# A change to a kernel

A Trainium2 kernel in raw Bass. Each change is traced through the code before it is run; then its result is given, and at the end why.

## The inputs

From the reference program:

~~~python
D_MODEL = 1024
BATCH = 1
SEQ = 256
DEPTH = 1
HEAD_DIM = 64
BLOCK = 128
N_META = 16
META_PAD = BLOCK - N_META
WINDOW = 128
ROPE_THETA = 10000.0
RMS_EPS = 1e-6
NEG_INF = -1e30
SWA_Q_HEADS = 16
SWA_KV_HEADS = 4
SWA_GROUP = SWA_Q_HEADS // SWA_KV_HEADS
SWA_WIDTH = SWA_Q_HEADS * HEAD_DIM
DIFF_HEADS = 8
DIFF_V_DIM = 2 * HEAD_DIM
DIFF_WIDTH = DIFF_HEADS * DIFF_V_DIM
D_FF = ((8 * D_MODEL // 3 + 255) // 256) * 256
QA_COLS = SWA_Q_HEADS * HEAD_DIM
KA_COLS = SWA_KV_HEADS * HEAD_DIM
VA_COLS = SWA_KV_HEADS * HEAD_DIM
QB_COLS = DIFF_HEADS * 2 * HEAD_DIM
KB_COLS = DIFF_HEADS * 2 * HEAD_DIM
VB_COLS = DIFF_WIDTH
GATE_COLS = 2 * D_MODEL
IN_COLS = QA_COLS + KA_COLS + VA_COLS + QB_COLS + KB_COLS + VB_COLS + GATE_COLS
DN_HEADS = 4
DN_DK = 128
DN_DV = 128
CONV_K = 4
CHUNK = 64
DSA_HEADS = 8
DSA_DH = 64
Q_RANK = 256
KV_RANK = 128
IDX_HEADS = 8
IDX_DIM = 64
TOPK_MAX = 256
Q_BLOCK = 128
NUM_BUCKETS = 32
MAX_DISTANCE = 128
MEM_LEN = 256
X_HEADS = 4
def setup_inputs(seed=0):
    out = dict(first_inputs(seed))
    for name, value in second_inputs(seed + 1).items():
        if name != "x":
            out[name + "_2"] = value
    return out
def setup_inputs(seed=0):
    import zlib
    import numpy as np
    out = dict(_drawn_inputs(seed))
    spreads = {}
    factors = {'attn_sink': 8.0,
     'lambda_k2': 5.773,
     'post_ffn_gain': 3.562,
     'g_mix_2': 3.544,
     'dn_norm_g_2': 8.0,
     'q_norm_g_2': 5.053,
     'kv_norm_g_2': 8.0,
     'kidx_ln_g_2': 5.594,
     'kidx_ln_b_2': 8.0,
     'g_xattn_2': 8.0,
     'g_mem_2': 8.0,
     'g_ffn_2': 6.349,
     'g_final_2': 2.798}
    for name, (base, spread) in spreads.items():
        noise = np.random.default_rng([zlib.crc32(name.encode()), seed]).standard_normal(out[name].shape)
        drawn = base * np.exp(spread * noise) if base else spread * noise
        out[name] = __import__('jax').numpy.asarray(drawn.astype(out[name].dtype))
    for name, factor in factors.items():
        out[name] = (out[name] * factor).astype(out[name].dtype)
    return out
~~~

## The kernel

This version passes the check below. Parts that the changes do not touch are left out, as marked.

~~~python
from contextlib import ExitStack
import numpy as np
import concourse.bass as bass
from concourse import mybir
F32 = mybir.dt.float32
F32R = mybir.dt.float32r
ALU = mybir.AluOpType
ACT = mybir.ActivationFunctionType
AX = mybir.AxisListType.X
MUL, ADD, SUB, MAX = ALU.mult, ALU.add, ALU.subtract, ALU.max
NEG = -1e30
NR, NM = 256, 16
# ... lines 13 to 23 left out
CB = {}
PC = {}
def spans(table, items):
    at = 0
    for name, n in items:
        table[name] = (at, n)
# ... lines 30 to 37 stand in the diff
def constants():
    p = np.arange(128)
    a = np.zeros((128, NCA), np.float32)
    b = np.zeros((128, NCB), np.float32)
    def put(arr, table, name, v):
        at, n = table[name]
        v = np.asarray(v, np.float32).reshape(v.shape[0], -1)
        arr[:v.shape[0], at:at + v.shape[1]] = v
# ... lines 46 to 53 left out
    band = np.zeros((128, 2, NT))
    for t in range(2):
        band[:, t, :NR] = np.where(abs(p[:, None] + 128 * t - np.arange(NR)[None]) <= 128, 0, NEG)
    put(a, CA, "band", band)
    i, j = p[:, None], p[None, :]
    same = i // 64 == j // 64
    put(b, CB, "tri", (i <= j) & same)
# ... lines 61 to 69 stand in the diff
    put(b, CB, "causal", causal)
    d = np.maximum(255 - np.arange(384), 0)
    ratio = np.log(np.maximum(d, 16).astype(np.float32) / np.float32(16)) / np.float32(np.log(8.0))
    large = 16 + (ratio * np.float32(16)).astype(np.int32)
    bucket = np.where(d < 16, d, np.minimum(large, 31))
    put(b, CB, "onehot", np.arange(32)[:, None] == bucket[None, ::-1])
# ... lines 76 to 78 left out
        self.sem, self.now, self.by, self.n, self.at, self.part = sem, now, by, 0, {}, {}
# ... lines 80 to 84 left out
class Lane:
    def __init__(self, e, counting):
        self.e, self.counting, self.seen = e, counting, {}
    def wait_ge(self, signal, *key):
        n = (signal.at.get(key[0], 1) if self.counting else signal.at[key[0]]) if key else signal.n
        if self.seen.get(signal, 0) < n:
            self.e.wait_ge(signal.sem, n)
            self.seen[signal] = n
# ... lines 93 to 99 left out
    return min(banks, key=lambda b: max([signal.part.get(k, 0) for signal, k in b.freed], default=-1))
# ... lines 101 to 112 left out
    live, at, gens = [], lag, list(gens)
# ... lines 114 to 193 left out
    def unit(token, name, form, at, n=256):
# ... lines 195 to 200 left out
    def crossed(form, units, first=0, then=()):
        i0, then = len(order), iter(then)
        for _, name, at in units:
# ... lines 204 to 231 left out
    def outs(name, first=((), ()), left=((), ()), right=((), ())):
# ... lines 233 to 330 left out
    at = []
    for (kind, h), first in zip(HEADS, STARTS):
# ... lines 333 to 420 left out
def program(nc, A, out):
    with ExitStack() as ctx:
# ... lines 423 to 433 left out
        SC, R2 = alias("SC", 4096, [("R2h", [128, 8, 256]), ("R2l", [128, 8, 256])])
        SD, R3b = alias("SD", 4096, [("R3bh", [128, 8, 256]), ("R3bl", [128, 8, 256])])
        SA, R3a = alias("SA", 4096, [("R3ah", [128, 8, 256]), ("R3al", [128, 8, 256])])
        X = sb("X", [128, 2, 1024])
        ca = sb("ca", [128, NCA - 128])
        pc = sb("pc", [128, NPC])
        F = sb("F", [128, 11264])
# ... lines 441 to 447 left out
        def signal(name, by=1):
            signals.append(Signal(ctx.enter_context(nc.semaphore(name)), now, by))
            return signals[-1]
# ... lines 451 to 461 left out
        rope_act, rope_dve, rope_pool = [signal("rope_" + n) for n in ("act", "dve", "pool")]
        val_pe, val_act, val_dve = [signal("val_" + n) for n in ("pe", "act", "dve")]
        swap_act, gate_act = signal("swap_act"), signal("gate_act")
        head_pe, head_act, head_dve, head_pool = [signal("head_" + n) for n in ("pe", "act", "dve", "pool")]
        merge_act, merge_dve, merge_pool = [signal("merge_" + n) for n in ("act", "dve", "pool")]
        post_act, post_dve, post_pool = [signal("post_" + n) for n in ("act", "dve", "pool")]
        mem_act = signal("mem_act")
# ... lines 469 to 475 stand in the diff
        cross_pe, cross_act, cross_dve = [signal("cross_" + n) for n in ("pe", "act", "dve")]
        fin_act, fin_dve, fin_pool = [signal("fin_" + n) for n in ("act", "dve", "pool")]
        pools = {"all": banks, "gemm": banks[0:3], "head": banks[3:8], "big": banks[0:2], "small": banks[2:8],
                 "four": banks[4:8]}
        pools.update((f"bank{i}", [b]) for i, b in enumerate(banks))
        held = {}
        def ps(*key):
            return held[key]
# ... lines 484 to 491 left out
        ident = ca[:, 0:128]
# ... lines 493 to 499 left out
        def rep(ap, n):
            return ap.unsqueeze(1).to_broadcast([ap.shape[0], n, ap.shape[1]])
# ... lines 502 to 540 left out
        turned = [ring[2 * i:2 * i + 2] for i in range(3)]
# ... lines 542 to 563 left out
        def cbf(name, k=0, n=None, rows=128):
            at = CB[name][0] + k
            return cb[0:rows, at:at + (n or CB[name][1])]
# ... lines 567 to 605 left out
        lam, nlam = lp[:, 5:6], lp[:, 6:7]
        hb = stat("hb", 16)
        subg = stat("subg", 1)
        def slot(ap):
# ... lines 610 to 630 stand in the diff
        cqT = SD[:, 0:512].rearrange("p (b n) -> p b n", b=2)
        ckT = SD[:, 512:768]
        ckN = SD[:, 768:1024].rearrange("p (t n) -> p t n", t=2)
        kiT = SD[:, 1024:1280]
# ... lines 635 to 645 left out
        onehot, rb = ta[0:32, 1152:1536], ta[0:32, 1536:1544]
# ... lines 647 to 658 left out
        def tensor(e, counting):
            p = Lane(e, counting)
            def claim(pool, key, *freed):
                b = next_bank(pools[pool])
                for signal_, k in b.freed:
                    p.wait_ge(signal_, k)
                b.freed = freed
                held[key] = b.t
                return b.t
            def tr(o, i):
                n = i.shape[0]
                return e.transpose(o, i, ident[0:n, 0:n])
# ... lines 671 to 738 left out
                        B = ps(s, "T", b - b % 2)
# ... lines 740 to 742 left out
                    B = ps(s, "T", b) if s in APART else claim(pool, (s, "T", b), (norm_dve, (s, "lo", b + 1)))
# ... lines 744 to 748 left out
            def first():
# ... lines 750 to 948 left out
            def four(t, o, f):
                for h in range(4):
                    m = f(o[:, 128 * h:128 * h + 128], t, h)
# ... lines 952 to 957 stand in the diff
                    p.wait_ge(delta_dve, "gg")
                    p.wait_ge(cb_in, 0)
                    mm(B[:, 0:8], cbf("tri"), gg)
                    mm(B[:, 8:16], cbf("same"), gg)
# ... lines 962 to 971 stand in the diff
                    for h in range(4):
                        p.wait_ge(conv_act, ("sq", 4 * k + h))
                        for t in range(2):
                            c = 64 * (4 * t + h)
                            m = mm(B[:, c:c + 64], XB[4 * k + h][:, 3 + 128 * t:131 + 128 * t], ones.to_broadcast([128, 64]))
                    m.then_inc(delta_pe(("ssq", k)))
                if name == "kn":
                    for t in range(2):
                        B = claim("small", ("kn", t), (delta_act, ("kd", t)))
                        four(t, B, lambda o, t, h: tr(o, KT[:, t, h, :])).then_inc(delta_pe(("kn", t)))
                if name == "v":
                    for b in range(8, 12):
                        p.wait_ge(conv_act, ("out", b))
                    for t in range(2):
                        B = claim("small", ("v", t), (delta_act, ("rv", t)))
                        four(t, B, lambda o, t, h: tr(o, CV[:, 8 + h, 128 * t:128 * t + 128])).then_inc(delta_pe(("v", t)))
# ... lines 988 to 1038 stand in the diff
                        B = claim("small", ("ws", k), (delta_dve, ("u", k)))
                        p.wait_ge(delta_dve, ("S", k - 1))
                        p.wait_ge(delta_dve, ("WT", t))
                        four(t, B, lambda o, t, h: mm(o[r], WT[:, t, h, r], S[:, h, :])).then_inc(delta_pe(("ws", k)))
                        B = claim("small", ("qs", k), (delta_act, ("o", k)))
                        four(t, B, lambda o, t, h: mm(o[r], QT[:, t, h, r], S[:, h, :])).then_inc(delta_pe(("qs", k)))
                        if k < 3:
                            p.wait_ge(delta_dve, ("u", k))
                    else:
                        p.wait_ge(delta_act, ("U", 0))
                    if k < 3:
                        B = claim("small", ("S", k), (delta_dve, ("S", k)))
                        p.wait_ge(delta_act, ("kd", 1))
# ... lines 1052 to 1060 stand in the diff
                    four(k, B, lambda o, t, h: tr(o, O1[:, t, h, :])).then_inc(delta_pe(("mix", k)))
            def dsa(name, k):
                if name == "vr":
                    B = claim("small", ("vr",), (dsa_dve, "vr"))
                    p.wait_ge(small_in, 0)
                    mm(B[0:8, 0:384], rb, onehot).then_inc(dsa_pe("vr"))
                if name == "pre1":
                    B = claim("small", ("cq",), (dsa_act, "cq"))
                    B2 = claim("small", ("ck",), (dsa_dve, "ck"))
# ... lines 1070 to 1095 left out
                if name == "index":
                    t, n = k // 2, TILES[k // 2][1]
                    for h in range(4 * (k % 2), 4 * (k % 2) + 4):
# ... lines 1099 to 1102 left out
                        mm(B[:, 0:n], QI[b0:b0 + 64, h // 2, 128 * t:128 * t + 128], kiT[b0:b0 + 64, 0:n]).then_inc(
                            dsa_pe(("rel", t, h)))
            def dsah(h, part):
                if part == 0 and h % 2 == 0:
                    p.wait_ge(dsa_act, ("qu", 2))
                    pair_ = [claim("small", ("qab", i), (dsa_act, ("qab", i))) for i in (h, h + 1)]
                    for i, B in zip((h, h + 1), pair_):
                        r = slice(64 * (i % 2), 64 * (i % 2) + 64)
                        mm(B[:, 0:256], wuk[r, h // 2, :], QU[r, h // 2, :]).then_inc(dsa_pe(("qab", i)))
                if part == 1:
# ... lines 1113 to 1116 left out
                    mm(B[:, 128:384], q[:, 128:256], ckT[:, :]).then_inc(dsa_pe(("ds", h)))
# ... lines 1118 to 1129 left out
                if part == 5 and h % 2:
                    B = claim("small", ("dm", h // 2), (dsa_dve, ("mix", h // 2)))
                    for i in (h - 1, h):
                        r0 = 64 * (i % 2)
                        p.wait_ge(dsa_act, ("ol", i))
                        mm(B[r0:r0 + 64, 0:256], wuv[:, i, :], OL[:, i % 4, :]).then_inc(dsa_pe(("dm", h // 2), ("wuv", i)))
# ... lines 1136 to 1171 left out
        def vector(e, counting):
# ... lines 1173 to 1183 left out
            def rows(s):
# ... lines 1185 to 1193 left out
                for c in range(2):
                    cs = slice(512 * c, 512 * c + 512)
# ... lines 1196 to 1199 left out
            def first():
# ... lines 1201 to 1206 left out
                for c, i in ((0, 0), (0, 1), (1, 0)):
                    cs = slice(512 * c, 512 * c + 512)
# ... lines 1209 to 1215 left out
                    stt(R1[1][:, b, 0:256], ps(s, "T", 2 * u)[:, b % 2 * 256:b % 2 * 256 + 256], GAIN[s](b),
                        f32(R1[0][:, b, 0:256]), MUL, SUB).then_inc(norm_dve((s, "lo", b)))
# ... lines 1218 to 1239 left out
                        stt(R[1][:, b + j, 0:256], ps(s, "T", b)[:, j * 256:(j + 1) * 256], gain(b + j),
                            f32(R[0][:, b + j, 0:256]), MUL, SUB).then_inc(norm_dve((s, "lo", b + j)))
# ... lines 1242 to 1433 left out
            def upu(f, j, part, i):
                if j in WIDE:
                    summed("u", f, j, part)
                if part:
# ... lines 1438 to 1448 left out
                    e.tensor_tensor(r[2], r[0][:, 512:1024].rearrange("p (b n) -> p b n", b=2), f32(r[1]), SUB).then_inc(
# ... lines 1450 to 1472 left out
            def delta(name, k):
# ... lines 1474 to 1486 left out
                if name == "gates2":
# ... lines 1488 to 1490 left out
                    for t in range(2):
                        stt(gg[:, 4 * t:4 * t + 4], tmp3[:, 4 * t:4 * t + 4], -1.0, ex[:, 0:4], MUL, MUL).then_inc(
                            delta_dve("gg"))
                if name == "cums0":
                    d.wait_ge(delta_pe, "cums")
                    e.tensor_copy(gc, ps("cums")[:, 0:32]).then_inc(delta_dve("gc"))
                    d.wait_ge(delta_dve, "gc")
                    ts(ngc, gc[:, 0:8], -1.0).then_inc(delta_dve("ngc"))
# ... lines 1499 to 1508 stand in the diff
                    if k:
                        ts(ssq, sums, 1e-6, None, ADD).then_inc(delta_dve(("ssq", 1)))
                        d.wait_ge(delta_dve, ("ssq", 1))
                        e.reciprocal(cs, ssq).then_inc(delta_dve("rec"))
                        d.wait_ge(delta_dve, "rec")
                        e.tensor_tensor(cs, cs, be, MUL).then_inc(delta_dve("cs"))
                        d.wait_ge(delta_dve, "cs")
                        d.wait_ge(delta_act, "edl")
                        e.tensor_tensor(edl, edl, cs, MUL).then_inc(delta_dve("edc"))
# ... lines 1518 to 1555 stand in the diff
                    t, r = k // 2, slice(64 * (k % 2), 64 * (k % 2) + 64)
                    if k:
                        d.wait_ge(delta_pe, ("ws", k))
                        u = U[r, t].rearrange("p h n -> p (h n)")
                        e.tensor_tensor(u, u, ps("ws", k)[r, :], SUB).then_inc(delta_dve(("u", k)))
                    else:
                        d.wait_ge(delta_pe, ("ssq", 0))
                        e.memset(O1[0:64, 0].rearrange("p h n -> p (h n)"), 0.0).then_inc(delta_dve("o0"))
# ... lines 1564 to 1569 stand in the diff
                            c = 8 * (k % 2) + 4 * t + h
# ... lines 1571 to 1576 stand in the diff
                if name == "rn_a":
                    k4 = slice(4 * k, 4 * k + 4)
                    d.wait_ge(delta_dve, ("o1", k))
                    for h in (2, 3):
                        ttr(SQ[:, k, h, :], O1[:, k, h, :], O1[:, k, h, :], 1.0, 0.0, MUL, ADD, so[:, 4 * k + h:4 * k + h + 1]).then_inc(
# ... lines 1582 to 1584 left out
                    stt(so[:, k4], so[:, k4], 4.0 / 128, epsq[:, k4], MUL, ADD).then_inc(delta_dve(("ms", k)))
                if name == "rn_z":
                    d.wait_ge(delta_pool, ("ro", k))
# ... lines 1588 to 1591 left out
                if name == "rn_b":
                    r = slice(128 * k, 128 * k + 128)
                    d.wait_ge(delta_act, ("mh", k))
                    stt(R3a[1][:, 0:4, r], ps("mix", k)[:, :].rearrange("p (h n) -> p h n", h=4), par("dn_norm"),
                        f32(R3a[0][:, 0:4, r]), MUL, SUB).then_inc(delta_dve(("mix", k)))
            def dsa(name, k):
# ... lines 1598 to 1600 left out
                if name == "pre0":
# ... lines 1602 to 1606 left out
                    for t in range(2):
                        ts(TL[:, t, 392:456], TL[:, t, 392:456], mn[:, t:t + 1], None, SUB).then_inc(dsa_dve("centred"))
# ... lines 1609 to 1628 left out
                if name == "index":
# ... lines 1630 to 1635 left out
                    for h in range(4 * (k % 2), 4 * (k % 2) + 4):
                        s = wix[:, 8 * t + h:8 * t + h + 1]
                        d.wait_ge(dsa_act, ("rel", t, h))
                        if h == 0:
                            stt(acc, rel[0][:, 0:n], s, cbf("causal", o, n), MUL, ADD).then_inc(dsa_dve(("acc", t, 0)))
# ... lines 1641 to 1650 left out
                if name == "bias":
                    d.wait_ge(dsa_dve, ("sc", 1))
                    ts(nmk, sc, MARK * 0.97, NEG, ALU.is_gt, MUL).then_inc(dsa_dve("nm0"))
                    d.wait_ge(dsa_dve, "nm0")
                    e.tensor_tensor(nmk, nmk, cbf("causal"), ADD).then_inc(dsa_dve("nm"))
            def dsah(h, part):
                er, mx = ers[h % 3], stat(("dsa", h % 3), 8)
                if part == 1:
                    d.wait_ge(dsa_pe, ("ds", h))
                    d.wait_ge(dsa_pool, ("bias", h))
# ... lines 1661 to 1713 left out
                    e.tensor_copy(PX[h % 2], ps("xt", h)[:, :]).then_inc(cross_dve(("pt", h)))
# ... lines 1715 to 1761 left out
        def scalar(e, counting):
            a = Lane(e, counting)
            def act(o, i, f=ACT.Copy, **kw):
                return e.activation(o, i, f, **kw)
# ... lines 1766 to 1770 left out
            def rows(s):
# ... lines 1772 to 1777 left out
                for c in range(2):
                    cs = slice(512 * c, 512 * c + 512)
                    a.wait_ge(norm_pool, (s, "rs", 1))
                    act(NORM[s][1][1][0:m, cs], v_[:, cs], scale=scale_of(s, 1)).then_inc(norm_act((s, "sc", c, 1)))
            def first():
# ... lines 1783 to 1791 left out
                    act(R1[0][:, b, 0:256], ps(s, "T", 2 * u)[:, b % 2 * 256:b % 2 * 256 + 256], scale=GAIN[s](b)).then_inc(
                        norm_act((s, "hi", b)))
# ... lines 1794 to 1806 left out
                        act(R[0][:, b + j, 0:256], ps(s, "T", b)[:, j * 256:(j + 1) * 256], scale=gain(b + j)).then_inc(
                            norm_act((s, "hi", b + j)))
# ... lines 1809 to 1853 left out
            def diff(h, part):
# ... lines 1855 to 1877 left out
                if part == "t":
# ... lines 1879 to 1881 left out
                    act(R3b[0][:, h, :], ps("O", x)[:, 256:512], scale=subg).then_inc(head_act(("oh", x)))
            def gate(u, j, i):
                if j:
# ... lines 1885 to 1887 left out
                    for k in range(2):
                        act(GA[:, 2 * u + k, :], ps("gate", u)[:, 256 * k:256 * k + 256], ACT.Tanh,
                            bias=hb[:, 2 * u + k:2 * u + k + 1], scale=0.5).then_inc(gate_act(u))
# ... lines 1891 to 1932 left out
            def conv(u, j, i):
# ... lines 1934 to 1937 left out
                act(CV[:, b, :], ps("conv", b)[:, 0:256], scale=par("conv", 4 * b + 3)).then_inc(conv_act(("in", b)))
# ... lines 1939 to 1944 left out
            def zg(u, part, i):
                if part and order[i][2][0]:
                    a.wait_ge(gemm, ("zg", u))
                    for t in range(2):
                        act(Z[:, t, :], ps("zg", u, t)[:, :], ACT.Tanh, scale=0.5).then_inc(zg_act(t))
            def delta(name, k):
                if name == "gates0":
                    a.wait_ge(tail_dve, 1)
                    act(thirds(be), TL[:, :, 0:4], ACT.Tanh, scale=0.5).then_inc(delta_act("be"))
                if name == "gates1":
                    a.wait_ge(delta_dve, "-|x|")
                    act(tmp3, tmp2, ACT.Exp).then_inc(delta_act("exp"))
                    act(ex[:, 0:4], par("a_log", 0, 4), ACT.Exp).then_inc(delta_act("a"))
# ... lines 1958 to 1960 left out
                if name == "cums1":
                    a.wait_ge(delta_dve, "gc")
                    act(eg, gc[:, 0:8], ACT.Exp).then_inc(delta_act("eg"))
                    act(last, gc[:, 16:32], ACT.Exp).then_inc(delta_act("last"))
# ... lines 1965 to 1981 stand in the diff
                    a.wait_ge(kv_out, 0)
                    for t in range(2):
                        a.wait_ge(delta_pe, ("kn", t))
                        for h in range(4):
                            k4 = 4 * t + h
                            act(RK[:, t, h, :], ps("kn", t)[:, 128 * h:128 * h + 128], scale=eg[:, k4:k4 + 1]).then_inc(
                                delta_act(("rk", t)))
                            act(KD[:, t, h, :], ps("kn", t)[:, 128 * h:128 * h + 128], scale=edl[:, k4:k4 + 1]).then_inc(
                                delta_act(("kd", t)))
                if name == "v":
                    a.wait_ge(delta_dve, "root")
                    for t in range(2):
                        a.wait_ge(delta_pe, ("v", t))
                        for h in range(4):
# ... lines 1996 to 2010 stand in the diff
                    t, r = k // 2, slice(64 * (k % 2), 64 * (k % 2) + 64)
                    a.wait_ge(delta_pe, ("qs", k))
                    a.wait_ge(delta_pe, ("ssq", 0))
                    for h in range(4):
                        act(O1[r, t, h, :], ps("qs", k)[r, 128 * h:128 * h + 128], scale=eg[r, 4 * t + h:4 * t + h + 1]).then_inc(
                            delta_act(("o", k)))
                if name == "rn_a":
                    a.wait_ge(delta_dve, ("o1", k))
                    for h in range(2):
                        act(SQ[:, k, h, :], O1[:, k, h, :], ACT.Square, accum_out=so[:, 4 * k + h:4 * k + h + 1]).then_inc(
                            delta_act(("so", k)))
                if name == "rn_b":
                    r = slice(128 * k, 128 * k + 128)
                    a.wait_ge(delta_pe, ("mix", k))
                    act(R3a[0][:, 0:4, r], ps("mix", k)[:, :].rearrange("p (h n) -> p h n", h=4), scale=par("dn_norm")).then_inc(
                        delta_act(("mh", k)))
            def dsa(name, k):
# ... lines 2028 to 2039 left out
                if name == "pre1":
                    a.wait_ge(gemm, ("mem", (1, 1)))
                    a.wait_ge(dsa_pe, "cq")
                    for b in range(2):
                        act(cqT[:, b, :], ps("cq")[:, 256 * b:256 * b + 256], scale=par("q_norm", b)).then_inc(dsa_act("cq"))
# ... lines 2045 to 2056 left out
            def dsah(h, part):
# ... lines 2058 to 2064 left out
                if part == 2:
                    a.wait_ge(dsa_dve, ("neg", h))
                    for t, (o, n) in enumerate(TILES):
                        act(er[:, o:o + n], er[:, o:o + n], ACT.Exp, bias=mx[:, 2 + t:3 + t], accum_out=mx[:, 4 + t:5 + t]).then_inc(
# ... lines 2069 to 2088 left out
            def cross(h, part):
                er, mx = EX[h % 2], stat(("x", h % 2), 8)
                if part == "x":
# ... lines 2092 to 2094 left out
                    for t in range(2):
                        act(er[:, 256 * t:256 * t + 256], ps("xs", h)[:, 256 * t:256 * t + 256], ACT.Exp, bias=mx[:, 2 + t:3 + t],
                            scale=row_scale("nxa")[:, t:t + 1], accum_out=mx[:, 4 + t:5 + t]).then_inc(
# ... lines 2098 to 2120 left out
            e.dma_start(pc[:, 0:8], A["params"][:, 0:8]).then_inc(mix_in(0), 16)
# ... lines 2122 to 2128 left out
        def gpsimd(e, counting):
# ... lines 2130 to 2138 left out
            def first():
# ... lines 2140 to 2171 left out
            def merge(u):
                for j in range(2):
                    pool.wait_ge(merge_act, (u, j))
                    e.tensor_tensor(R2[1][:, 2 * u + j, :], GS[:, u, 256 * j:256 * j + 256], f32(R2[0][:, 2 * u + j, :]),
                                    SUB).then_inc(merge_pool(("mg", 2 * u + j)))
# ... lines 2177 to 2187 left out
            def cbload():
                pool.wait_ge(post_dve, ("p2", 1))
                e.dma_start(cb, A["const_b"][:, 0:CB["onehot"][0]]).then_inc(cb_in(0), 16)
            def smallload():
                small_ = ((wuq, A["w_uq_2"].rearrange("a (k p) n -> p (a k) n", p=128)),
# ... lines 2193 to 2195 left out
                          (onehot, A["const_b"][0:32, CB["onehot"][0]:NCB]))
                pool.wait_ge(merge_dve, ("sum", 3))
                for o, i in small_:
                    e.dma_start(o, i).then_inc(small_in(0), 16)
            def kvout():
                pool.wait_ge(mem_act, (1, 1, 1))
# ... lines 2202 to 2207 stand in the diff
                if b in CONV_POOL:
                    pool.wait_ge(conv_act, ("in", b))
                    pool.wait_ge(conv_dve, "zc")
                    for k in range(3):
# ... lines 2212 to 2216 left out
            def delta(name, k):
                if name == "ssq" and k:
                    pool.wait_ge(delta_dve, ("ssq", 1))
                    power(rn, ssq).then_inc(delta_pool("rn"))
                if name == "rn_a":
                    k4 = slice(4 * k, 4 * k + 4)
                    pool.wait_ge(delta_dve, ("ms", k))
                    power(ro[:, k4], so[:, k4]).then_inc(delta_pool(("ro", k)))
# ... lines 2225 to 2235 left out
            def dsah(h, part):
                if part == 0:
# ... lines 2238 to 2242 left out
                    e.tensor_tensor(er[:, 0:128], BR[:, h, 127::-1], nmk[:, 0:128], ADD).then_inc(dsa_pool(("bias", h)))
                    e.tensor_tensor(er[:, 128:384], BR[:, h, ::-1], nmk[:, 128:384], ADD).then_inc(dsa_pool(("bias", h)))
# ... lines 2245 to 2359 left out
~~~

## The check

Each version is built for the chip and then run in the instruction-level simulator with its race detector on. The run must end, and the outputs must be finite and agree with the reference within bounds. A version can fail by a data race, a semaphore race, a deadlock, NaN or inf, wrong values, a read of memory that it has not written, or a refusal by the build. The simulator fills memory that was never written with NaN and refuses most reads of bytes that still belong to an earlier tile.

## Change 1, to the kernel above

~~~diff
--- before.py
+++ after.py
@@ -30,8 +30,8 @@
         at += n
     return at
 NCA = spans(CA, [("ident", 128), ("cos", NT), ("sin", NT), ("band", 2 * NT), ("eight", 128)])
-NCB = spans(CB, [("tri", 128), ("same", 128), ("sel0", 128), ("sel1", 128), ("mu", 128),
-                 ("lev", 768), ("causal", 384), ("onehot", 384)])
+NCB = spans(CB, [("tri", 128), ("same", 128), ("sel0", 128), ("sel1", 128), ("mu", 64), ("low", 64),
+                 ("one64", 64), ("lev", 384), ("causal", 384), ("onehot", 384)])
 NPC = spans(PC, [("pre_mix", 8), ("b_gate", 16), ("subln", 1), ("pre_ffn", 8), ("g_mix", 8), ("dn_norm", 1),
                  ("q_norm", 2), ("kv_norm", 1), ("g_xattn", 8), ("g_mem", 8), ("g_ffn", 8), ("ki_g", 1),
                  ("ki_b", 1), ("conv", 48), ("sink", 16), ("a_log", 4), ("dt_bias", 4), ("lam", 256)])
@@ -61,9 +61,14 @@
     put(b, CB, "same", same)
     put(b, CB, "sel0", (i < 64) & (j >= 0))
     put(b, CB, "sel1", (i >= 64) & (j >= 0))
-    put(b, CB, "mu", np.where((j >= i) & same, 0, NEG))
+    i, j = p[:, None] % 64, p[None, :64]
+    put(b, CB, "mu", np.where(j >= i, 0, NEG))
+    put(b, CB, "low", i <= j)
+    put(b, CB, "one64", i == j)
     lev = [(i // (2 * s) == j // (2 * s)) & (i % (2 * s) >= s) & (j % (2 * s) < s) for s in (1, 2, 4, 8, 16, 32)]
-    put(b, CB, "lev", np.concatenate([lev[0].T, *lev[1:]], 1))
+    turned = (j // 2 == i // 2) & (j % 2 >= 1) & (i % 2 < 1)
+    put(b, CB, "lev", np.concatenate([turned, *lev[1:]], 1))
+    i, j = p[:, None], p[None, :]
     causal = np.zeros((128, 384))
     causal[:, :128] = np.where(j <= i, 0, FAR)
     causal[:, 256:] = np.where(j <= i, 0, FAR)
@@ -469,7 +474,7 @@
         ffn_act, ffn_dve = signal("ffn_act"), signal("ffn_dve")
         tail_dve, zg_act, zg_dve = signal("tail_dve"), signal("zg_act"), signal("zg_dve")
         conv_act, conv_dve, conv_pool = [signal("conv_" + n) for n in ("act", "dve", "pool")]
-        delta_pe, delta_act, delta_dve, delta_pool = [signal("delta_" + n) for n in ("pe", "act", "dve", "pool")]
+        delta_pe, delta_pc, delta_act, delta_dve, delta_pool = [signal("delta_" + n) for n in ("pe", "pc", "act", "dve", "pool")]
         dsa_pe, dsa_act, dsa_dve, dsa_pool = [signal("dsa_" + n) for n in ("pe", "act", "dve", "pool")]
         add_act, add_dve, add_pool = [signal("add_" + n) for n in ("act", "dve", "pool")]
         query_act = signal("query_act")
@@ -610,21 +615,23 @@
             return ap.rearrange("p (t h n) -> p t h n", t=2, h=4)
         XF = F[:, 0:3072]
         CF = F[:, 3108:6180]
-        XT, SQ, O1 = [slot(XF[:, 1024 * i:1024 * (i + 1)]) for i in range(3)]
+        S1, SQ, O1 = [slot(XF[:, 1024 * i:1024 * (i + 1)]) for i in range(3)]
         RV, RK = [slot(SA[:, 2048 * i:2048 * i + 1024]) for i in range(2)]
         QT, KT = [CF[:, 1024 * i:1024 * (i + 1)].rearrange("p (h t n) -> p t h n", h=4, t=2) for i in range(2)]
         U = slot(CF[:, 1024:2048])
-        DT, WT, KD, Xi = [slot(SC[:, 1024 * i:1024 * (i + 1)]) for i in range(4)]
-        LT = slot(F[:, 9388:10412])
-        T1 = SA[:, :].rearrange("p (t n) -> p t n", t=2)[:, :, 1536:2048].rearrange("p t (h n) -> p t h n", h=4)
-        QKT = DT
-        S, S2 = XT[:, 0], XT[:, 0].rearrange("p h n -> p (h n)")
+        WT, KD = [slot(SC[:, 1024 * i:1024 * (i + 1)]) for i in (1, 2)]
+        S, S2 = S1[:, 0], S1[:, 0].rearrange("p h n -> p (h n)")
+        DTf, Xif, LTf, T1f, XTf = SC[:, 0:512], SC[:, 3072:3584], F[:, 9388:9900], SA[:, 1536:2048], F[:, 512:1024]
+        DT, Xi, LT, T1, XT = [m.rearrange("p (k n) -> p k n", k=8) for m in (DTf, Xif, LTf, T1f, XTf)]
+        CHUNKS = (slice(0, 64), slice(64, 128))
         be, gg, tmp, tmp2, tmp3, ex = [stat("dn" + n, 8) for n in ("be", "gg", "t1", "t2", "t3", "ex")]
         gc, last = stat("gc", 32), stat("last", 16)
         ngc, eg, edl, cs = [stat("dn" + n, 8) for n in ("ngc", "eg", "edl", "cs")]
         ssq, epsq, rn, so, ro = [stat("dn" + n, 8) for n in ("ssq", "epsq", "rn", "so", "ro")]
         def flat(s, t):
             return s[:, t].rearrange("p h n -> p (h n)")
+        def eight_of(b):
+            return b[:, :].rearrange("p (k n) -> p k n", k=8)
         def thirds(a):
             return a.rearrange("p (t h) -> p t h", t=2)
         BR = SE[:, 0:2048].rearrange("p (h n) -> p h n", h=8)
@@ -952,6 +959,13 @@
                 return m
             def mm(o, a, b):
                 return e.matmul(o, a, b, start=True, stop=True)
+            def turned64(o, i, r):
+                return mm(o, i, cbf("one64")[r, :])
+            def blocks(key, B, f):
+                for q in range(8):
+                    first, second = [f(B[r, 64 * q:64 * q + 64], r, q) for r in CHUNKS]
+                first.then_inc(delta_pc(key))
+                second.then_inc(delta_pe(key))
             def delta(name, k):
                 if name == "cums0":
                     B = claim("small", ("cums",), (delta_dve, "gc"))
@@ -962,10 +976,8 @@
                     mm(B[:, 16:24], cbf("sel0"), gg)
                     mm(B[:, 24:32], cbf("sel1"), gg).then_inc(delta_pe("cums"))
                 if name == "decay0":
-                    for t in range(2):
-                        B = claim("small", ("decay", t), (delta_dve, ("dect", t)))
-                        four(t, B, lambda o, t, h: mm(o, gg[:, 4 * t + h:4 * t + h + 1].to_broadcast([128, 128]),
-                                                      cbf("tri"))).then_inc(delta_pe(("decay", t)))
+                    B = claim("small", ("decay",), (delta_dve, "dect"))
+                    blocks("decay", B, lambda o, r, q: mm(o, gg[r, q:q + 1].to_broadcast([64, 64]), cbf("low")[r, :]))
                 if name == "ssq":
                     B = claim("small", ("ssq", k), (delta_dve, ("ssq", k)))
                     p.wait_ge(set_dve, "one")
@@ -988,51 +1000,53 @@
                 if name == "kk":
                     for b in range(4, 8):
                         p.wait_ge(conv_act, ("out", b))
-                    for t in range(2):
-                        B = claim("small", ("kk", t), (delta_dve, ("LT", t)))
-                        four(t, B, lambda o, t, h: mm(o, KT[:, t, h, :], KT[:, t, h, :])).then_inc(delta_pe(("kk", t)))
+                    B = claim("small", ("kk",), (delta_dve, "LT"))
+                    blocks("kk", B, lambda o, r, q: mm(o, KT[:, q // 4, q % 4, r], KT[:, q // 4, q % 4, r]))
                 if name == "kq":
                     for b in range(4):
                         p.wait_ge(conv_act, ("out", b))
-                    for t in range(2):
-                        B = claim("small", ("kq", t), (delta_dve, ("QK", t)))
-                        four(t, B, lambda o, t, h: mm(o, KT[:, t, h, :], QT[:, t, h, :])).then_inc(delta_pe(("kq", t)))
+                    B = claim("small", ("kq",), (delta_dve, "QK"))
+                    blocks("kq", B, lambda o, r, q: mm(o, KT[:, q // 4, q % 4, r], QT[:, q // 4, q % 4, r]))
                 if name == "xi0":
-                    for t in range(2):
-                        B = claim("small", ("xi0", t), (delta_act, ("xi0", t)))
-                        p.wait_ge(delta_dve, ("xt", 0, t))
-                        four(t, B, lambda o, t, h: tr(o, XT[:, t, h, :])).then_inc(delta_pe(("xi0", t)))
+                    B = claim("small", ("xi0",), (delta_act, "xi0"))
+                    p.wait_ge(delta_dve, ("xt", 0))
+                    blocks("xi0", B, lambda o, r, q: turned64(o, XT[r, q, :], r))
                 if name == "lev_a":
-                    for t in range(2):
-                        B = claim("small", ("t1", k, t), (delta_dve, ("t1", k, t)))
-                        p.wait_ge(delta_dve, ("LT", t))
-                        p.wait_ge(*((delta_dve, ("xi", k - 1, t)) if k > 1 else (delta_act, ("xi0", t))))
-                        four(t, B, lambda o, t, h: mm(o, LT[:, t, h, :], Xi[:, t, h, :])).then_inc(delta_pe(("t1", k, t)))
-                if name == "lev_b":
-                    for t in range(2 if k < 5 else 0):
-                        B = claim("small", ("xi", k, t), (delta_dve, ("xi", k, t)))
-                        p.wait_ge(delta_dve, ("t1", k, t))
-                        p.wait_ge(*((delta_act, ("xt", k - 1, t)) if k > 1 else (delta_dve, ("xt", 0, t))))
-                        four(t, B, lambda o, t, h: mm(o, XT[:, t, h, :], T1[:, t, h, :])).then_inc(delta_pe(("xi", k, t)))
-                    for t in range(2 if k == 5 else 0):
-                        B = claim("small", ("xt", k, t), (delta_dve, ("xt", k, t)))
-                        p.wait_ge(delta_dve, ("t1", k, t))
-                        p.wait_ge(delta_act, ("xt", k - 1, t))
-                        four(t, B, lambda o, t, h: mm(o, T1[:, t, h, :], XT[:, t, h, :])).then_inc(delta_pe(("xt", k, t)))
+                    B = claim("small", ("t1", k), (delta_dve, ("t1", k)))
+                    p.wait_ge(delta_dve, "LT")
+                    p.wait_ge(*((delta_dve, ("xi", k - 1)) if k > 1 else (delta_act, "xi0")))
+                    blocks(("t1", k), B, lambda o, r, q: mm(o, LT[r, q, :], Xi[r, q, :]))
+                if name == "lev_b" and k < 5:
+                    B = claim("small", ("xi", k), (delta_dve, ("xi", k)))
+                    p.wait_ge(delta_dve, ("t1", k))
+                    p.wait_ge(*((delta_act, ("xt", k - 1)) if k > 1 else (delta_dve, ("xt", 0))))
+                    blocks(("xi", k), B, lambda o, r, q: mm(o, XT[r, q, :], T1[r, q, :]))
+                if name == "lev_b" and k == 5:
+                    B = claim("small", ("dxt", k), (delta_dve, ("xt", k)))
+                    p.wait_ge(delta_dve, ("t1", k))
+                    p.wait_ge(delta_act, ("xt", k - 1))
+                    blocks(("xt", k), B, lambda o, r, q: mm(o, T1[r, q, :], XT[r, q, :]))
                 if name == "lev_c":
-                    for t in range(2):
-                        B = claim("small", ("xt", k, t), (delta_act, ("xt", k, t)))
-                        p.wait_ge(delta_dve, ("xi", k, t))
-                        four(t, B, lambda o, t, h: tr(o, Xi[:, t, h, :])).then_inc(delta_pe(("xt", k, t)))
+                    B = claim("small", ("dxt", k), (delta_act, ("xt", k)))
+                    p.wait_ge(delta_dve, ("xi", k))
+                    blocks(("xt", k), B, lambda o, r, q: turned64(o, Xi[r, q, :], r))
                 if name == "uw":
                     for t in range(2):
                         B = claim("small", ("U", t), (delta_act, ("U", t)))
-                        B2 = claim("small", ("WT", t), (delta_dve, ("WT", t)))
-                        p.wait_ge(delta_dve, ("xt", 5, t))
+                        p.wait_ge(delta_dve, ("xt", 5))
                         p.wait_ge(delta_act, ("rv", t))
-                        four(t, B, lambda o, t, h: mm(o, XT[:, t, h, :], RV[:, t, h, :])).then_inc(delta_pe(("U", t)))
+                        for h in range(4):
+                            first, second = [mm(B[r, 128 * h:128 * h + 128], XT[r, 4 * t + h, :], RV[r, t, h, :]) for r in CHUNKS]
+                        first.then_inc(delta_pc(("U", t)))
+                        second.then_inc(delta_pe(("U", t)))
+                    for t in range(2):
+                        B = claim("small", ("WT", t), (delta_dve, ("WT", t)))
                         p.wait_ge(delta_act, ("rk", 1))
-                        four(t, B2, lambda o, t, h: mm(o, RK[:, t, h, :], XT[:, t, h, :])).then_inc(delta_pe(("WT", t)))
+                        for h in range(4):
+                            first, second = [mm(B[:, 128 * h + r.start:128 * h + r.stop], RK[r, t, h, :], XT[r, 4 * t + h, :])
+                                             for r in CHUNKS]
+                        first.then_inc(delta_pc(("WT", t)))
+                        second.then_inc(delta_pe(("WT", t)))
                 if name == "chunk":
                     t, r = k // 2, slice(64 * (k % 2), 64 * (k % 2) + 64)
                     if k:
@@ -1052,9 +1066,12 @@
                         four(t, B, lambda o, t, h: mm(o, KD[r, t, h, :], U[r, t, h, :])).then_inc(delta_pe(("S", k)))
                 if name == "o1":
                     B = claim("small", ("o1", k), (delta_dve, ("o1", k)))
-                    p.wait_ge(delta_dve, ("QK", k))
+                    p.wait_ge(delta_dve, "QK")
                     p.wait_ge(delta_dve, ("u", 2 * k + 1))
-                    four(k, B, lambda o, t, h: mm(o, QKT[:, t, h, :], U[:, t, h, :])).then_inc(delta_pe(("o1", k)))
+                    for h in range(4):
+                        first, second = [mm(B[r, 128 * h:128 * h + 128], DT[r, 4 * k + h, :], U[r, k, h, :]) for r in CHUNKS]
+                    first.then_inc(delta_pc(("o1", k)))
+                    second.then_inc(delta_pe(("o1", k)))
                 if name == "rn_b":
                     B = claim("four", ("mix", k), (delta_dve, ("mix", k)))
                     p.wait_ge(delta_dve, ("z", k))
@@ -1499,10 +1516,9 @@
                     e.tensor_tensor(edl, gc[:, 8:16], gc[:, 0:8], SUB).then_inc(delta_dve("edl"))
                 if name == "decay0":
                     d.wait_ge(kv_out, 0)
-                    for t in range(2):
-                        b3 = ps("decay", t)[:, :].rearrange("p (h n) -> p h n", h=4)
-                        d.wait_ge(delta_pe, ("decay", t))
-                        e.tensor_tensor(DT[:, t], b3, rep(cbf("mu"), 4), ADD).then_inc(delta_dve(("dect", t)))
+                    d.wait_ge(delta_pc, "decay")
+                    d.wait_ge(delta_pe, "decay")
+                    e.tensor_tensor(DT, eight_of(ps("decay")), rep(cbf("mu"), 8), ADD).then_inc(delta_dve("dect"))
                 if name == "ssq":
                     d.wait_ge(delta_pe, ("ssq", k))
                     sums = ps("ssq", k)[:, :].rearrange("p (b n) -> p b n", b=8)[:, :, 0]
@@ -1518,38 +1534,38 @@
                     else:
                         ts(epsq, sums, 128 * 4e-6, 128 * 4e-12, MUL, ADD).then_inc(delta_dve(("ssq", 0)))
                 if name == "kk":
-                    for t in range(2):
-                        d.wait_ge(delta_pe, ("kk", t))
-                        d.wait_ge(delta_act, ("dts", t))
-                        e.tensor_tensor(flat(LT, t), ps("kk", t)[:, :], flat(DT, t), MUL).then_inc(delta_dve(("LT", t)))
+                    d.wait_ge(delta_pc, "kk")
+                    d.wait_ge(delta_pe, "kk")
+                    d.wait_ge(delta_act, "dts")
+                    e.tensor_tensor(LTf, ps("kk")[:, :], DTf, MUL).then_inc(delta_dve("LT"))
                 if name == "kq":
-                    for t in range(2):
-                        d.wait_ge(delta_pe, ("kq", t))
-                        e.tensor_tensor(flat(DT, t), ps("kq", t)[:, :], flat(DT, t), MUL).then_inc(delta_dve(("QK", t)))
+                    d.wait_ge(delta_pc, "kq")
+                    d.wait_ge(delta_pe, "kq")
+                    e.tensor_tensor(DTf, ps("kq")[:, :], DTf, MUL).then_inc(delta_dve("QK"))
                 if name == "inv":
-                    for t in range(2):
-                        d.wait_ge(delta_dve, ("LT", t))
-                        e.tensor_tensor(XT[:, t], LT[:, t], rep(cbf("lev", 0, 128), 4), MUL).then_inc(delta_dve(("xt0", t)))
-                        d.wait_ge(delta_dve, ("xt0", t))
-                        e.tensor_tensor(XT[:, t], rep(ident, 4), XT[:, t], SUB).then_inc(delta_dve(("xt", 0, t)))
+                    d.wait_ge(delta_dve, "LT")
+                    e.tensor_tensor(XT, LT, rep(cbf("lev", 0, 64), 8), MUL).then_inc(delta_dve("xt0"))
+                    d.wait_ge(delta_dve, "xt0")
+                    e.tensor_tensor(XT, rep(cbf("one64"), 8), XT, SUB).then_inc(delta_dve(("xt", 0)))
                 if name == "lev_a":
-                    for t in range(2):
-                        d.wait_ge(delta_pe, ("t1", k, t))
-                        e.tensor_tensor(T1[:, t], ps("t1", k, t)[:, :].rearrange("p (h n) -> p h n", h=4),
-                                        rep(cbf("lev", 128 * k, 128), 4), MUL).then_inc(delta_dve(("t1", k, t)))
-                if name == "lev_b":
-                    for t in range(2 if k < 5 else 0):
-                        d.wait_ge(delta_pe, ("xi", k, t))
-                        d.wait_ge(delta_act, ("xi0", t))
-                        e.tensor_tensor(flat(Xi, t), flat(Xi, t), ps("xi", k, t)[:, :], SUB).then_inc(delta_dve(("xi", k, t)))
-                    for t in range(2 if k == 5 else 0):
-                        d.wait_ge(delta_pe, ("xt", k, t))
-                        e.tensor_tensor(flat(XT, t), flat(XT, t), ps("xt", k, t)[:, :], SUB).then_inc(delta_dve(("xt", k, t)))
+                    d.wait_ge(delta_pc, ("t1", k))
+                    d.wait_ge(delta_pe, ("t1", k))
+                    e.tensor_tensor(T1, eight_of(ps("t1", k)), rep(cbf("lev", 64 * k, 64), 8), MUL).then_inc(delta_dve(("t1", k)))
+                if name == "lev_b" and k < 5:
+                    d.wait_ge(delta_pc, ("xi", k))
+                    d.wait_ge(delta_pe, ("xi", k))
+                    d.wait_ge(delta_act, "xi0")
+                    e.tensor_tensor(Xif, Xif, ps("xi", k)[:, :], SUB).then_inc(delta_dve(("xi", k)))
+                if name == "lev_b" and k == 5:
+                    d.wait_ge(delta_pc, ("xt", k))
+                    d.wait_ge(delta_pe, ("xt", k))
+                    e.tensor_tensor(XTf, XTf, ps("dxt", k)[:, :], SUB).then_inc(delta_dve(("xt", k)))
                 if name == "v":
                     d.wait_ge(delta_pool, "rn")
                     e.tensor_tensor(rn, rn, ssq, MUL).then_inc(delta_dve("root"))
                 if name == "uw":
                     for t in range(2):
+                        d.wait_ge(delta_pc, ("WT", t))
                         d.wait_ge(delta_pe, ("WT", t))
                         e.tensor_copy(flat(WT, t), ps("WT", t)[:, :]).then_inc(delta_dve(("WT", t)))
                 if name == "chunk":
@@ -1564,6 +1580,7 @@
                     if k < 3:
                         d.wait_ge(delta_pe, ("S", k))
                         if k == 0:
+                            d.wait_ge(delta_pc, ("WT", 1))
                             d.wait_ge(delta_pe, ("WT", 1))
                             e.tensor_copy(S2, ps("S", 0)[:, :]).then_inc(delta_dve(("S", 0)))
                         for h in range(4 if k else 0):
@@ -1571,6 +1588,7 @@
                             stt(S[:, h, :], S[:, h, :], last[:, c:c + 1], ps("S", k)[:, 128 * h:128 * h + 128], MUL,
                                 ADD).then_inc(delta_dve(("S", k)))
                 if name == "o1":
+                    d.wait_ge(delta_pc, ("o1", k))
                     d.wait_ge(delta_pe, ("o1", k))
                     d.wait_ge(delta_act, ("o", 2 * k + 1))
                     e.tensor_tensor(flat(O1, k), flat(O1, k), ps("o1", k)[:, :], ADD).then_inc(delta_dve(("o1", k)))
@@ -1965,17 +1983,14 @@
                     a.wait_ge(delta_dve, "edl")
                     act(edl, edl, ACT.Exp).then_inc(delta_act("edl"))
                 if name == "decay1":
-                    for t in range(2):
-                        for h in range(4):
-                            k4 = 4 * t + h
-                            a.wait_ge(delta_dve, ("dect", t))
-                            act(DT[:, t, h, :], DT[:, t, h, :], ACT.Exp, bias=ngc[:, k4:k4 + 1]).then_inc(delta_act("dt"))
+                    a.wait_ge(delta_dve, "dect")
+                    for q in range(8):
+                        act(DT[:, q, :], DT[:, q, :], ACT.Exp, bias=ngc[:, q:q + 1]).then_inc(delta_act("dt"))
                 if name == "scale":
                     a.wait_ge(delta_dve, "cs")
                     a.wait_ge(delta_act, "dt")
-                    for t in range(2):
-                        for h in range(4):
-                            act(DT[:, t, h, :], DT[:, t, h, :], scale=cs[:, 4 * t + h:4 * t + h + 1]).then_inc(delta_act(("dts", t)))
+                    for q in range(8):
+                        act(DT[:, q, :], DT[:, q, :], scale=cs[:, q:q + 1]).then_inc(delta_act("dts"))
                 if name == "kn":
                     a.wait_ge(delta_act, "eg")
                     a.wait_ge(delta_dve, "edc")
@@ -1996,15 +2011,16 @@
                             act(RV[:, t, h, :], ps("v", t)[:, 128 * h:128 * h + 128], scale=rn[:, 4 * t + h:4 * t + h + 1]).then_inc(
                                 delta_act(("rv", t)))
                 if name == "xi0":
-                    for t in range(2):
-                        a.wait_ge(delta_pe, ("xi0", t))
-                        act(flat(Xi, t), ps("xi0", t)[:, :]).then_inc(delta_act(("xi0", t)))
+                    a.wait_ge(delta_pc, "xi0")
+                    a.wait_ge(delta_pe, "xi0")
+                    act(Xif, ps("xi0")[:, :]).then_inc(delta_act("xi0"))
                 if name == "lev_c":
-                    for t in range(2):
-                        a.wait_ge(delta_pe, ("xt", k, t))
-                        act(flat(XT, t), ps("xt", k, t)[:, :]).then_inc(delta_act(("xt", k, t)))
+                    a.wait_ge(delta_pc, ("xt", k))
+                    a.wait_ge(delta_pe, ("xt", k))
+                    act(XTf, ps("dxt", k)[:, :]).then_inc(delta_act(("xt", k)))
                 if name == "uw":
                     for t in range(2):
+                        a.wait_ge(delta_pc, ("U", t))
                         a.wait_ge(delta_pe, ("U", t))
                         act(flat(U, t), ps("U", t)[:, :]).then_inc(delta_act(("U", t)))
                 if name == "chunk" and k:
@@ -2202,6 +2218,7 @@
                 e.dma_start(kept, SC[:, :]).then_inc(kv_out(0), 16)
             def kvin():
                 pool.wait_ge(kv_out, 0)
+                pool.wait_ge(delta_pc, ("o1", 1))
                 pool.wait_ge(delta_pe, ("o1", 1))
                 e.dma_start(SC[:, :], kept).then_inc(kv_in(0), 16)
             def taps(b):
~~~

### Trace

1. Hunks in order.
- CB table: `mu` 128→64, new `low` and `one64` (64 each), `lev` 768→384.
- constants(): `i` becomes p%64, `j` runs 0..63; `turned` replaces `lev[0].T`.
- New semaphore `delta_pc`.
- Aliases: DT=SC[0:512], Xi=SC[3072:3584], LT=F[9388:9900], T1=SA[1536:2048], XT=F[512:1024], each [128,8,64]. S stays at F[0:512].
- PE helpers `turned64` and `blocks`. decay0, kk, kq, xi0 and lev_a/b/c each use one bank holding 8 blocks × 2 chunks.
- uw: the U loop, then the WT loop, each in pairs of chunks. o1 likewise.
- DVE, ACT and `kvin`: flat operands, with paired `delta_pc`/`delta_pe` waits.

2. Constants. `i` is [128,1] and `j` is [1,64], so each array is [128,64], and `lev` is 6×64=384 columns. `turned` (j odd, i even, same pair) is the transpose of lev[0] inside a 64 block. `i, j` are restored before `causal`. `cbload` slices by `CB["onehot"][0]`, now 512+192+384+384=1472 against 1792 before, so cb shrinks. `cbf("lev", 64*k, 64)` at k=5 reads 320:384, in range.

3. Values of decay0. At q, r the output is out[m,n] = sum over p≤n of gg[p,q] within the chunk. That equals the diagonal block of the old `tri` product. Adding `mu` and the bias `ngc[:, q]` gives gc[n]−gc[m] for n≥m. q=4t+h, and `q // 4, q % 4` match t and h. The DT, LT, T1, Xi and XT blocks are the old diagonal blocks; the old off-diagonal parts were zero. `turned64` computes XT[r].T @ I64, an exact transpose. The arithmetic holds.

4. Array tiles in `blocks`. Operands and output both use `r`. Chunk 0 is row tile 0, writing partitions 0..63 (quadrants 0,1). Chunk 1 is row tile 64, writing partitions 64..127 (quadrants 2,3). q=0 writes columns 0:64 and q=7 writes 448:512 of one bank. Can the two collide? The Trainium skill, "PSUM — Partial Sum Buffer", measures the collision of different row tiles per bank × quadrant, and finds different quadrants of one bank clean between engines. It also quotes AWS's stricter wording, that different row tiles cannot access the same bank at the same time. Under the measured rule these pairs are disjoint; under the quoted rule they are a first suspect. kk and kq contract over all 128 partitions and differ only in column tile, which that page permits. U and o1 write `B[r, 128*h:...]` and have the same shape as decay0.

5. The WT loop. `mm(B[:, 128*h + r.start:128*h + r.stop], RK[r, t, h, :], XT[r, 4*t+h, :])`. lhsT is [64,128], so M=128 and the output covers all 128 partitions.
- t=0, h=0: the first matmul is row tile 0, columns 0:64, quadrants 0..3. The second is row tile 64, columns 64:128, quadrants 0..3, in the same bank B.
- h=2: columns 256:320 and 320:384. h=3: columns 384:448 and 448:512.
Does anything stand between the two? They come from one list comprehension with no wait, and the increments are attached only to the last pair. The Trainium skill, "TensorE: Matmul & The Clock Gate", states that matmuls start and end in program order but that those on different row groups overlap, starting about 4 ns apart. Ordered completion therefore does not separate the writes. The PSUM page states that two TensorE writes from different row tiles of one tiling mode into one bank × quadrant raise the collision at four or more fp32 columns, that a different address in the same bank × quadrant still collides, and that software must synchronise them. Here each write has 64 columns. The old code used K=128 for WT, a single tile. The conflict is new and arises on every h and both t.

6. Zero regions. Every matmul has `start=True, stop=True` and none accumulates. Clearing bits leaves the data, so packed blocks survive. All 128×512 elements of each bank are written before the full-bank reads, so no unwritten PSUM is read.

7. Semaphores. Each `blocks` call increments `delta_pc` once and `delta_pe` once under the same key. Every consumer of a changed key waits on both: decay, kk, kq, xi0, t1, xi, xt, U, WT, o1. PE increments ("xt",k) for k=1..4 in lev_c and for k=5 in lev_b; ACT and DVE wait on matching keys. Bank keys ("dxt",k) match `ps("dxt", k)`. The freed keys "dect", "LT", "QK", "xi0" and ("xt",k) are all produced. The body of Signal and the semaphore total are left out; one semaphore is added.

8. Bank claims in uw. The order is now U0, U1, WT0, WT1 from a pool of six banks. The release of U needs only the U matmuls, and the release of WT only the WT matmuls. No cycle forms.

9. New alias XT=F[512:1024]. These bytes lie inside XF, which appears to hold XB; the definition of XB is left out. The old XT covered F[0:1024], with t=1 on exactly these bytes. The new first write, `inv`, follows "LT". The old write to these bytes followed ("LT",1), after the same kk waits on conv outputs 4..7. No wait has been lost. S at F[0:512] no longer overlaps XT. Its write at k=0 follows `delta_pe ("S",0)` and ("WT",1).

10. DT reuse. ACT's scale waits "dt". DVE kk waits "dts". DVE kq overwrites DT after DVE kk reads it. The old code had the same pair without a wait per t; whether `inv`, with its wait on "LT", sits between them depends on the schedule, which is left out. o1 reads DT after "QK". `kvin` overwrites SC after both o1 signals. The `ngc` read in decay1 follows "dect", a later count of the same `delta_dve` signal, provided cums0 precedes decay0, as gg's use implies.

11. Xi, T1 and XT across levels. lev_a at k waits ("xi",k−1). DVE overwrites T1 after PE's ("t1",k), which comes later in PE order than the reads of ("xi",k−1). ACT's XT write waits PE ("xt",k), after the lev_b read of XT. DVE's Xi update at k precedes lev_c through ("xi",k), and the next update follows PE ("xi",k+1). These hold. The `one64` reads on PE follow the `cb_in` wait in cums0.

12. Legality. Start partitions 0 and 64 agree between lhsT and rhs in every new matmul. DVE operations take at most one PSUM input, and their SBUF inputs start at partition 0. Space shrinks.

13. Weighing. Values, keys and SBUF ordering close. What remains is the unsynchronised writes from different row tiles into one bank. The WT pairs share bank and quadrants on every schedule, which is the case the Trainium skill names as a collision. The partition-disjoint pairs from decay0 onward conflict only under the stricter per-bank wording, and all but o1's come earlier. Both are of the same kind. The forecast is a PSUM bank conflict, at the latest in the WT matmuls of uw.

Verdict before the run: it fails with a data race (chance of passing: 27 in 100).

### Result

The version failed with a data race.

~~~text
PsumBankConflict: PSUM bank conflict (core 0): PE WRITE(ps4) and the earlier PE WRITE(ps4) both use PSUM bank 4, partitions 0-31, and nothing orders them: the earlier instruction is PE instruction #4241 and engine PE is only synchronized with PE instructions through #4211. PSUM collision: two Tensor Engine matmuls from different row tiles (stationary operands at SBUF partitions 0 and 64, tiling mode 64x128) write the same PSUM bank quadrant (partitions 0-127 and 0-127) without ordering. The PE array runs different row tiles of one tiling mode concurrently; on trn2 this is NRT error 1004 (PSUM_COLLISION) at 4 or more fp32 columns per matmul and silently wrong sums at 1-2 columns.
Prior Instruction I-4922 :  PE Matmult wait:S[dsa_act]>=37 out=[dt.float32@ps4_set:[[512, 128], [1, 64]]] in=[dt.float32@F_set+512:[[11264, 64], [1, 64]], dt.float32@SA_set+2048:[[4096, 64], [1, 128]]] start_tensor_calc=True stop_tensor_calc=True tile_size=(64, 128) tile_position=(0, 0) 
Current Instruction I-4923 :  PE Matmult out=[dt.float32@ps4_set+64:[[512, 128], [1, 64]]] in=[dt.float32@F_set+721408:[[11264, 64], [1, 64]], dt.float32@SA_set+264192:[[4096, 64], [1, 128]]] start_tensor_calc=True stop_tensor_calc=True tile_size=(64, 128) tile_position=(64, 0) 
~~~

## Trying a fix

Step 5 found this. ps4 offsets 0 and 64 are the first WT pair; SA_set+2048 is RK, F_set+512 is XT, and tile positions (0, 0) and (64, 0) are its chunks. A repair must order the second row tile after the first, for both t.

~~~diff
--- before.py
+++ after.py
@@ -1043,9 +1043,9 @@
                         B = claim("small", ("WT", t), (delta_dve, ("WT", t)))
                         p.wait_ge(delta_act, ("rk", 1))
-                        for h in range(4):
-                            first, second = [mm(B[:, 128 * h + r.start:128 * h + r.stop], RK[r, t, h, :], XT[r, 4 * t + h, :])
-                                             for r in CHUNKS]
-                        first.then_inc(delta_pc(("WT", t)))
-                        second.then_inc(delta_pe(("WT", t)))
+                        r = CHUNKS[0]
+                        four(t, B, lambda o, t, h: mm(o[:, r], RK[r, t, h, :], XT[r, 4 * t + h, :])).then_inc(delta_pc(("WT", t)))
+                        p.wait_ge(delta_pc, ("WT", t))
+                        r = CHUNKS[1]
+                        four(t, B, lambda o, t, h: mm(o[:, r], RK[r, t, h, :], XT[r, 4 * t + h, :])).then_inc(delta_pe(("WT", t)))
                 if name == "chunk":
                     t, r = k // 2, slice(64 * (k % 2), 64 * (k % 2) + 64)
~~~

All four writes of row tile 0 end before `delta_pc` reaches the awaited count, so row tile 64 starts alone in the bank. The count needs only matmuls already issued, so no cycle forms, and keys, columns and bank claims stay as they were. The pairs of `blocks` and U ran before the stop unflagged, and o1 has their shape. The chunk steps, o1 and left-out readers of the moved aliases have not yet run, which is the remaining risk. Chance of passing: 77 in 100.

The patched version passed the check.

The run confirms that ordering the two row tiles within each bank lets this check pass; the patched version was not run on a chip. The patch cures the fault and gives up the overlap of the chunks' WT matmuls within each t. The try's "must order" is too strict: a separate bank for each row tile would also meet the rule. The forecast's "ran before the stop unflagged" rests, for `kq`, on the left-out schedule: the WT inputs need the other `blocks` calls, while "QK" is awaited later, in `o1`.

## Why change 1 failed

The rule, from the message and the Trainium skill, "PSUM — Partial Sum Buffer": writes from different row tiles of one tiling mode into one bank × quadrant must be ordered, even at different columns. Before the change WT contracted over all 128 partitions, in a single row tile, so queue order was enough.

A chip would meet this fault too: that page gives error 1004 at four or more fp32 columns, and these writes have 64 (not run on a chip).

The trace in hindsight. Step 5 decided it.

Step 4 says U and o1 "have the same shape as decay0": that holds for the row tiles and the partition split, but their outputs are [64,128], decay0's [64,64]. For the same reason the try's "o1 has their shape" holds in full only for U.

The second suspect, the partition-disjoint pairs of steps 4 and 13, stays in the patched version, so the checker goes by bank × quadrant. AWS's per-bank wording, quoted in the skill, is stricter, and the pass settles nothing about the chip. Steps 7, 9 and 10 rested on left-out lines: Signal, XB and the schedule.

To carry over. When a matmul is split over row tiles, as here from K=128 into K=64 at start partitions 0 and 64, list the bank and quadrants of each output: two row tiles of one tiling mode writing the same bank × quadrant need separate banks or quadrants, a wait or an explicit drain, because disjoint columns do not keep them apart.
